# A change to a kernel

A Trainium2 kernel in raw Bass. Each change is traced through the code before it is run; then its result is given, and at the end why.

## The inputs

From the reference program:

~~~python
D_MODEL = 2048
BATCH = 1
SEQ = 128
DEPTH = 1
DEC_BATCH = 1
DEC_SEQ = 512
PAST_LEN = 128
GRID_W = 64
MIX_WIDTH = D_MODEL
GLA_WIDTH = MIX_WIDTH // 2
POOL_WIDTH = MIX_WIDTH - GLA_WIDTH
GLA_HEADS = 4
GLA_DV = GLA_WIDTH // GLA_HEADS
GLA_DK = GLA_DV // 2
GLA_KEY_WIDTH = GLA_HEADS * GLA_DK
GLA_GATE_RANK = 16
GLA_GATE_TEMP = 16.0
GLA_CHUNK = 64
POOL_WINDOWS = (2, 4, 8, 16)
POOL_GROUPS = len(POOL_WINDOWS)
POOL_GROUP_DIM = POOL_WIDTH // POOL_GROUPS
D_FF = ((8 * D_MODEL + 2) // 3 + 255) // 256 * 256
ALPHA = (2 * DEPTH) ** 0.25
BETA = (8 * DEPTH) ** -0.25
LN_EPS = 1e-5
Q_OFF = 0
K_OFF = Q_OFF + GLA_KEY_WIDTH
V_OFF = K_OFF + GLA_KEY_WIDTH
G_OFF = V_OFF + GLA_WIDTH
AF_OFF = G_OFF + GLA_WIDTH
AB_OFF = AF_OFF + GLA_GATE_RANK
P_OFF = AB_OFF + GLA_GATE_RANK
IN_WIDTH = P_OFF + POOL_WIDTH
kernel_name = 'hymba_gla_pool_dit_step'
_drawn_inputs = setup_inputs
def setup_inputs(seed: int = 0) -> dict:
    key = jax.random.key(seed)
    ks = jax.random.split(key, 22)
    nrm = lambda k, shape, s: jax.random.normal(k, shape, jnp.float32) * s
    return {
        'x_prompt': nrm(ks[0], (BATCH, SEQ, D_MODEL), 1.0),
        'x_sample': nrm(ks[1], (DEC_BATCH, DEC_SEQ, D_MODEL), 1.0),
        'state_gla': nrm(ks[2], (DEPTH, 2, DEC_BATCH, GLA_HEADS, GLA_DK, GLA_DV), 0.5),
        'c': nrm(ks[3], (DEC_BATCH, D_MODEL), 1.0),
        'c_ctx': nrm(ks[4], (D_MODEL,), 1.0),
        'ln_in_g': 1.0 + nrm(ks[5], (D_MODEL,), 0.05),
        'ln_in_b': nrm(ks[6], (D_MODEL,), 0.02),
        'w_ada': nrm(ks[7], (DEPTH, D_MODEL, 6 * D_MODEL), 0.5 * D_MODEL ** -0.5),
        'b_ada': nrm(ks[8], (DEPTH, 6 * D_MODEL), 0.02),
        'w_in': nrm(ks[9], (DEPTH, D_MODEL, IN_WIDTH), D_MODEL ** -0.5),
        'w_a2': nrm(ks[10], (DEPTH, 2, GLA_GATE_RANK, GLA_KEY_WIDTH), GLA_GATE_RANK ** -0.5),
        'b_a': nrm(ks[11], (DEPTH, 2, GLA_KEY_WIDTH), 0.5),
        'gla_norm_g': 1.0 + nrm(ks[12], (DEPTH, GLA_WIDTH), 0.05),
        'w_pool': nrm(ks[13], (DEPTH, POOL_GROUPS, POOL_GROUP_DIM, POOL_GROUP_DIM), POOL_GROUP_DIM ** -0.5),
        'pool_scale': 1.0 + nrm(ks[14], (DEPTH, POOL_WIDTH), 0.1),
        'w_out': nrm(ks[15], (DEPTH, MIX_WIDTH, D_MODEL), BETA * MIX_WIDTH ** -0.5),
        'ln1_g': 1.0 + nrm(ks[16], (DEPTH, D_MODEL), 0.05),
        'ln1_b': nrm(ks[17], (DEPTH, D_MODEL), 0.02),
        'w_gu': nrm(ks[18], (DEPTH, D_MODEL, 2 * D_FF), D_MODEL ** -0.5),
        'w_down': nrm(ks[19], (DEPTH, D_FF, D_MODEL), BETA * D_FF ** -0.5),
        'ln2_g': 1.0 + nrm(ks[20], (DEPTH, D_MODEL), 0.05),
        'ln2_b': nrm(ks[21], (DEPTH, D_MODEL), 0.02),
    }
def setup_inputs(seed=0):
    import zlib
    import numpy as np
    out = dict(_drawn_inputs(seed))
    spreads = {}
    factors = {'state_gla': 8.0,
     'gla_norm_g': 21.546,
     'pool_scale': 5.799,
     'ln1_b': 2.814,
     'ln2_b': 2.772}
    for name, (base, spread) in spreads.items():
        noise = np.random.default_rng([zlib.crc32(name.encode()), seed]).standard_normal(out[name].shape)
        drawn = base * np.exp(spread * noise) if base else spread * noise
        out[name] = __import__('jax').numpy.asarray(drawn.astype(out[name].dtype))
    for name, factor in factors.items():
        out[name] = (out[name] * factor).astype(out[name].dtype)
    return out
~~~

## The kernel

This version passes the check below. Parts that the changes do not touch are left out, as marked.

~~~python
import numpy as np
import concourse.bass as bass
from concourse import mybir
F32 = mybir.dt.float32
F32R = mybir.dt.float32r
U32 = mybir.dt.uint32
ALU = mybir.AluOpType
ACT = mybir.ActivationFunctionType
P = 128
D = 2048
KT = D // P
N_PROMPT, N_SAMPLE = 128, 512
# ... lines 13 to 34 left out
SC, SH = 0, 1
V_OFF, G_OFF, A_OFF, P_OFF = 1024, 2048, 3072, 3104
K_ARR = 2 * RANK + 1
def unit_plan():
# ... lines 39 to 42 left out
    def gate(h):
        return [("g", h, 0, G_OFF + h * DV), ("g", h, 1, G_OFF + h * DV + P)]
    plan += head(0)
    for h in range(1, HEADS):
        plan += gate(h - 1) + head(h)
    plan += [("p", j // 2, j % 2, P_OFF + j * P) for j in range(8)]
    plan += gate(HEADS - 1)
    return plan
PLAN = unit_plan()
assert len(PLAN) == N_IN
# ... lines 53 to 74 left out
W_U, W_MIX = 0, 10240
W_ROWS = (12800, 10240)
X_FIRST, S_TMP = 10240, 15360
D_RAW = 10240
DG = 4
N_DG = FB // DG
N_DOWN = 5 * N_DG
LAST_A, LAST_B = 3 * N_DG, 4 * N_DG
TAIL = 3
def down_unit(j):
    b, g = divmod(j, N_DG)
    return min(b, 3), g, ((0, TT), (0, TAIL), (TAIL, TT))[max(0, b - 2)]
HK = KT // 2
VER = HK * HALF
QUAD = HK * P
B11, B21, B22, T2, T3, T4, T1, B12 = range(8)
X_SLOT = {B21: 0, B22: 2, T2: 1, T3: 3}
SLOT_AFTER = (B21, T2, B22, T3)
PLAIN = 2
N_PLAIN, ITEMS = 8 * PLAIN, 6 * PLAIN
N_PROD = N_PLAIN + 7 * (FB - PLAIN)
N_ITEM = N_PROD - N_PLAIN + ITEMS
A11, A12, A21, A22, S1 = range(5)
W_OF = (A11, A12, A12, A11, A21, A22, S1)
PLAIN_Q = (A11, A21, A12, A22)
PLAIN_PAIR, PLAIN_HALF = (0, 1, 1, 0), (0, 0, 1, 1)
PLAIN_BANK = ((1, 2), (3, 4), (5, 6), (7, 0))
TURN_V, TURN_S = (0, 6), (7, 3, 7, 5)
def turn_bank_s(a):
    return TURN_S[a % 2 + (0 if a < HK else 2)]
def turned_of(engine, a):
    if a < 4:
        return (a if engine == "v" else 4 + a), 0
    if a < HK:
        return HK + (a - 4 if engine == "v" else a), 0
    return (a - HK if engine == "v" else a), 1
def prod_of(n):
    return PLAIN + (n - N_PLAIN) // 7, (n - N_PLAIN) % 7
LOW = 16384
PRO_ROW, PRO_TMP = 0, 1024
H_SCORE, H_ROW = 0, 2048
H_CARRY = 640
F_A, F_B, F_SIL, F_HF = 0, 640, 960, 1280
G_GATE, G_BIAS, G_LN = 0, 1024, 1536
HIGH = 2560
STEP = 2048
SECTIONS = ((1, SC), (0, SH))
FIRST_STEPS = 32
RING = 2
ADA = [(2, "row", 0), (4, "col", SC), (3, "col", SH), (5, "row", 1)]
X_AFTER = {0: 2, 1: 3, 2: 4}
UNIT_AFTER = {7: 0, 8: 1, 11: 2, 31: 3}
TURN_AFTER = {0: (0,), 1: (1,), 2: (2, 3), 3: (4,)}
FIRST_SLOT = (0, 1, 2, 3, 4, 5, 6, 7, 0, 1, 2, 5, 6, 7, 8, 0, 1, 2, 9, 6, 7, 8, 1, 6, 2, 9, 7, 8, 2, 9, 7, 8)
N_FIRST = 10
EARLY = 3
# ... lines 131 to 137 stand in the diff
        gap = [[], [], [], []]
        steps.append([n, gap])
    def put(n, quarter, *items):
        n, quarter = n + quarter // 4, quarter % 4
        steps[n][1][quarter].extend(items)
# ... lines 143 to 170 stand in the diff
            flat.append(("main", n, quarter))
# ... lines 172 to 181 stand in the diff
        uses = []
        for c in need.get(kind, ""):
            x = "AB".index(c)
            uses.append((x, used[x]))
            used[x] += 1
        out.append((kind, a, b, uses))
    fills.extend(used)
    return out
FILLS = []
SCHEDULE = add_pairs(make_schedule(), FILLS)
USES = {(kind, a, b): uses for kind, a, b, uses in SCHEDULE}
def stage_uses():
    out = []
    for kind, a, b, _ in SCHEDULE:
        if kind == "evac" and PLAN[a][0] in "vg":
            out.append((PLAN[a][0],) + PLAN[a][1:3])
        if kind == "poolmm":
            out += [("y", a, 0), ("y", a, 1)]
    return out
STAGE = stage_uses()
STAGE_AT = {key: i for i, key in enumerate(STAGE)}
def spills_before(i, slot):
    return sum(1 for k in range(i) if k % 2 == slot and STAGE[k][0] != "v")
def chunk_order(d):
    pr, sa = list(range(P_CH)), list(range(P_CH, NCH))
    return (pr, sa) if d == 0 else (pr[::-1], sa[::-1])
def state_slot(d):
    pr, sa = chunk_order(d)
    slots = {pr[1]: 0}
    slots.update({c: 1 + j for j, c in enumerate(sa)})
    return slots
def outer_col(i):
    return (i % 2) * 512 + (i % 4 // 2) * 256
FINAL = 9
def backbone(nc, x_all, state_gla, w_ada, w_in_b, wa2, w_pool_l, w_out, w_gu_b, w_down, consts,
             vecs, rcnt, rows, y_all, new_state):
    xn_d = nc.dram_tensor("normed_scratch", (TT, P, D), F32, kind="Internal").ap()
    hid_d = nc.dram_tensor("hidden_scratch", (FB, P, T), F32, kind="Internal").ap()
    mix_d = nc.dram_tensor("mixed_scratch", (KT, P, T), F32, kind="Internal").ap()
    gs_d = nc.dram_tensor("silu_g_scratch", (8, P, T), F32, kind="Internal").ap()
    mod_d = nc.dram_tensor("gates_scratch", (2, 2, D), F32, kind="Internal").ap()
    x_t = x_all.rearrange("(t p) d -> t p d", p=P)
    y_t = y_all.rearrange("(t p) d -> t p d", p=P)
    w_ada_v = w_ada.rearrange("(m k p) (g q c) -> g q m p k c", p=P, k=4, g=6, q=4)
    w_out_v = w_out.rearrange("(kg k p) (nb c) -> nb kg p k c", kg=4, k=4, p=P, nb=4)
    w_down_v = w_down.rearrange("(g k p) (nb c) -> nb g p k c", g=N_DG, k=DG, p=P, nb=4)
    perm = nc.alloc_sbuf_tensor("perm", [P, N_PERM], F32)
    with nc.sbuf_tensor("x_raw", [P, 2 * KT * T], F32) as x_raw:
        pass
    x_hi = nc.alloc_sbuf_tensor("x_hi", [P, KT, T], F32R)
    x_lo = nc.alloc_sbuf_tensor("x_lo", [P, KT, T], F32R)
    raw_w = nc.alloc_sbuf_tensor("raw_w", [P, 2, UNIT], F32)
    w_hi = nc.alloc_sbuf_tensor("w_hi", [P, 2, UNIT], F32R)
    w_lo = nc.alloc_sbuf_tensor("w_lo", [P, 2, UNIT], F32R)
    with nc.sbuf_tensor("low", [P, LOW], F32) as low:
        pass
# ... lines 238 to 328 left out
        at = F_HF + T * (b % 2) + HALF * half
# ... lines 330 to 374 left out
    state_in = sem("state_in")
    scanned = sem("scanned")
    final_state = sem("final_state")
    state_out = sem("state_out")
# ... lines 379 to 452 left out
        at = TAIL * P if j >= LAST_B else 0
# ... lines 454 to 456 left out
    def hid_raw(j):
        slot = lo(D_RAW + DG * T * (j % 2), DG * T).rearrange("p (k c) -> p k c", k=DG)
        return slot[:, :, hid_cols(j)[1]]
# ... lines 460 to 463 left out
    def scan_index(h, d):
        return 2 * h + d
# ... lines 466 to 470 left out
    def _(sp):
# ... lines 472 to 490 left out
        def load_ada(i):
# ... lines 492 to 496 left out
            sp.dma_start(ring_slot(i), w_ada_v[ADA[a // 4][0], a % 4, i % 4]).then_inc(ada_in[i % RING], 16)
# ... lines 498 to 510 left out
        for kind, a, b, uses in SCHEDULE:
            g = scan_index(a, b)
            if kind == "main" and b == 2 and a < 2:
                continue
# ... lines 515 to 518 left out
            elif kind == "ada":
                i = 4 * a + b
                if i + RING < ADA_STEPS:
                    load_ada(i + RING)
            elif kind == "row_store":
                x, k = USES["adasum", a, 0][0]
                sp.wait_ge(drained[x], k + 1)
                sp.dma_start(mod_d[ADA[a // 4][2], :, (a % 4) * 512:(a % 4) * 512 + 512],
                             high[0:2, H_ROW:H_ROW + 512]).then_inc(row_out, 16)
            elif kind == "wa":
                if a:
                    x, k = USES["gate", a - 1, 1][0]
# ... lines 531 to 533 left out
            elif kind == "state":
                if g:
                    for x, k in USES["mix", (g - 1) // 2, (g - 1) % 2]:
                        sp.wait_ge(filled[x], k + 1)
                sp.dma_start(lo(L_ST + 256, 256), state_gla[b, a]).then_inc(state_in, 16)
            elif kind == "final":
                sp.wait_ge(final_state, g + 1)
                sp.dma_start(new_state[b, a], lo(L_ST + FINAL * 256, 256)).then_inc(state_out, 16)
# ... lines 542 to 545 left out
            elif kind == "main" and b == 3 and PLAN[a][0] == "p" and PLAN[a][2] == 0:
                g = PLAN[a][1]
                if g:
                    for x, k in USES["poolmm", g - 1, 0]:
                        sp.wait_ge(filled[x], k + 1)
                else:
                    sp.wait_ge(ada_used, ADA_STEPS)
# ... lines 553 to 580 left out
        for x, k in USES["poolmm", 3, 0]:
# ... lines 582 to 584 left out
        for i in range(2, N_OUT):
# ... lines 586 to 588 left out
            if i == 3:
# ... lines 590 to 594 left out
                sp.wait_ge(state_out, 16 * 2 * HEADS)
# ... lines 596 to 699 left out
    def _(pool):
# ... lines 701 to 707 left out
        pool.wait_ge(ada_used, ADA_STEPS)
# ... lines 709 to 730 left out
    def _(act):
# ... lines 732 to 797 left out
            return ap[:, half * HALF:(half + 1) * HALF]
        def stage_slot(i):
            return lo(L_STAGE + (i % 2) * T, T)
        def stage_free(i):
            if i < 2:
                return
            key = STAGE[i - 2]
            if key[0] == "v":
                x, k = USES[("vT",) + key[1:]][0]
                act.wait_ge(filled[x], k + 1)
            else:
                act.wait_ge(spilled[i % 2], 16 * spills_before(i - 1, i % 2))
        def evac(n):
            kind, h, j, _ = PLAN[n]
            act.wait_ge(unit_used, n + 1)
            if n == 0:
                act.wait_ge(h_split, KT)
            if kind == "a":
                for half in range(2):
                    ins = nc.scalar.activation(half_of(low[0:2 * RANK, L_AT:L_AT + T], half),
                                               ps[0:2 * RANK, main_bank(n, half), 0:HALF], ACT.Copy)
                ins.then_inc(zin_evac, 1)
            elif kind in "qk":
                if h:
                    act.wait_ge(qe_done, 2 * h)
                    act.wait_ge(ke_done, 2 * h)
                dst = lo(L_Q if kind == "q" else L_K, T)
                for half in range(2):
                    ins = nc.scalar.activation(half_of(dst, half), zin(n, half), ACT.Copy,
                                               scale=DK ** -0.5 if kind == "q" else 1.0)
                ins.then_inc(zin_evac, 1)
            elif kind == "v":
                i = STAGE_AT["v", h, j]
                stage_free(i)
                for half in range(2):
                    ins = nc.scalar.activation(half_of(stage_slot(i), half), zin(n, half), ACT.Copy)
                ins.then_inc(zin_evac, 1)
            elif kind == "g":
                i = STAGE_AT["g", h, j]
                stage_free(i)
                for half in range(2):
                    ins = nc.scalar.activation(half_of(stage_slot(i), half), zin(n, half), ACT.Silu)
                ins.then_inc(zin_evac, 1)
                act.wait_ge(zin_evac, n + 1)
                act.dma_start(gs_d[2 * h + j], stage_slot(i)).then_inc(spilled[i % 2], 16)
            else:
                act.wait_ge(pads_zero, 1)
                jj = 2 * h + j
                if jj:
                    act.wait_ge(pooled, jj)
                grid = lo(L_PA + PPR, ROWS * PROW).rearrange("p (r c) -> p r c", r=ROWS)
                first = (HALF - N_PROMPT) // GRID_W
                nc.scalar.activation(lo(L_PA + PAD, N_PROMPT), zin(n, 0)[:, 0:N_PROMPT], ACT.Copy)
                nc.scalar.activation(grid[:, 0:first, PAD:PAD + GRID_W],
                                     zin(n, 0)[:, N_PROMPT:HALF].rearrange("p (r c) -> p r c", c=GRID_W),
                                     ACT.Copy)
                nc.scalar.activation(grid[:, first:ROWS, PAD:PAD + GRID_W],
# ... lines 855 to 861 stand in the diff
                    split_in(a + 3 if a < 2 else a + 2)
            elif kind == "vT":
                x, k = uses[0]
                if a and b == 0:
                    for xx, kk in USES["mix", a - 1, 1]:
                        act.wait_ge(filled[xx], kk + 1)
                act.wait_ge(filled[x], k + 1)
                nc.scalar.activation(tiles(lo(L_V, TT * DV), DV)[:, :, b * P:(b + 1) * P],
                                     tiles(pair(x)), ACT.Copy).then_inc(drained[x], 1)
            elif kind == "gate":
                x, k = uses[0]
                e = lo(L_E, T)
                act.wait_ge(gate_split, g + 1)
                nc.scalar.activation(e, pair(x), ACT.Abs).then_inc(drained[x], 1)
                act.wait_ge(drained[x], k + 1)
                link(nc.scalar.activation(e, e, ACT.Exp, scale=-1.0))
                nc.scalar.activation(e, e, ACT.Ln, bias=1.0).then_inc(softplus, 1)
            elif kind == "cum":
                act.wait_ge(bdiff, g + 1)
                nc.scalar.activation(cols(C_DEC, NCH), cols(C_BL, NCH), ACT.Exp, scale=GATE_SCALE)
                nc.scalar.activation(lo(L_E, T), lo(L_LA, T), ACT.Exp, scale=GATE_SCALE).then_inc(expb, 1)
                nc.scalar.activation(lo(L_E3, T), lo(L_E3, T), ACT.Exp, scale=GATE_SCALE).then_inc(expd, 1)
                act.wait_ge(qe_done, g + 1)
                nc.scalar.activation(lo(L_E, T), lo(L_LA, T), ACT.Exp, scale=-GATE_SCALE).then_inc(expn, 1)
            elif kind == "score":
                x, k = uses[1]
                act.wait_ge(filled[x], k + 1)
                act.wait_ge(expn, g + 1)
                nc.scalar.activation(lo(L_LA, T), pair(x), ACT.Copy).then_inc(drained[x], 1)
            elif kind == "square":
                for x, k in USES["mix", a, 1]:
                    act.wait_ge(drained[x], k + 1)
                nc.scalar.activation(lo(L_E, 2 * T), lo(L_O, 2 * T), ACT.Square).then_inc(squared, 1)
            elif kind == "norm":
                x, k = uses[0]
                act.wait_ge(filled[x], k + 1)
                nc.scalar.activation(lo(L_LA, T), pair(x), ACT.Ln, scale=1.0 / DV,
                                     bias=cols(C_EPS, 1)).then_inc(drained[x], 1)
                act.wait_ge(drained[x], k + 1)
                nc.scalar.activation(lo(L_LA, T), lo(L_LA, T), ACT.Exp, scale=-0.5).then_inc(rms_done, 1)
            elif kind == "poolmm":
                for blk, (x, k) in enumerate(uses):
                    i = STAGE_AT["y", a, blk]
                    stage_free(i)
                    act.wait_ge(filled[x], k + 1)
                    nc.scalar.activation(stage_slot(i), pair(x), ACT.Copy,
                                         scale=vec(V_PSC + 2 * a + blk, 1)).then_inc(drained[x], 1)
                    act.wait_ge(drained[x], k + 1)
                    act.dma_start(mix_d[8 + 2 * a + blk], stage_slot(i)).then_inc(spilled[i % 2], 16)
            elif kind == "adarow":
                act.wait_ge(ada_used, 4 * a + 4)
                rows_out = sum(1 for i in range(a) if ADA[i // 4][1] == "row")
                if a and ADA[(a - 1) // 4][1] == "row":
                    act.wait_ge(row_out, 16 * rows_out)
                elif a:
                    xx, kk = USES["adacol", a - 1, 0][0]
                    act.wait_ge(filled[xx], kk + 1)
                nc.scalar.activation(high[:, H_ROW:H_ROW + 512], ps[:, 3, :], ACT.Copy).then_inc(ada_row, 1)
            elif kind == "adasum":
                x, k = uses[0]
# ... lines 922 to 1085 left out
    def _(dve):
# ... lines 1087 to 1104 left out
        def affine(t, tile, gain, shift, done, n):
            dve.wait_ge(normed, n)
            link(nc.vector.tensor_tensor(tile, tile, gain, ALU.mult))
            nc.vector.tensor_tensor(tile, tile, shift, ALU.add).then_inc(done, 1)
# ... lines 1109 to 1118 left out
        def add_bias(i, q, dst, src, done):
            bias = b_ada_col[:, i, 4 * q:4 * q + 4].unsqueeze(2).to_broadcast([P, 4, 2])
            nc.vector.tensor_tensor(dst, src, bias, ALU.add).then_inc(done, 1)
# ... lines 1122 to 1134 left out
        def split_tile(src, k, done):
            link(nc.vector.tensor_copy(x_hi[:, k, :], src))
            nc.vector.tensor_tensor(x_lo[:, k, :], src, x_hi[:, k, :].bitcast(F32),
                                    ALU.subtract).then_inc(done, 1)
# ... lines 1139 to 1148 left out
                add_bias(section, q, mod_col[:, section, 4 * q:4 * q + 4, :],
                         ps[:, 6 + g, 0:8].rearrange("p (k c) -> p k c", c=2), mod_cols)
            dve.wait_ge(mod_cols, 2 * q + 2)
            fold_norm(V_LNIN, 4 * q, 4)
            if q == 0:
                split_rest(0)
            for k in range(4 * q, 4 * q + 4):
                dve.wait_ge(h_tmp, k + 1)
                split_tile(high[:, PRO_TMP + (k % 2) * T:PRO_TMP + (k % 2) * T + T], k, h_split)
            if q == 0:
                split_rest(1)
        def pool_tile(grp, j):
            w = WINDOWS[grp]
            jj = 2 * grp + j
            out = lo(L_POOLED + j * T, T)
            rc = lo(L_RC, T)
            pa, pb, pc = L_PA, L_PB, L_PC
            if jj >= 2:
                for x, k in USES["poolmm", grp - 1, 0]:
                    dve.wait_ge(filled[x], k + 1)
            if j == 0:
                dve.wait_ge(pool_in, 32 * (grp + 1))
            src, n, s, dst = lo(pa, PPR), PPR, 1, pb
            while s < w:
                n -= s
                link(nc.vector.tensor_tensor(lo(dst, n), src[:, 0:n], src[:, s:s + n], ALU.add))
                src, dst, s = lo(dst, n), (pc if dst == pb else pb), 2 * s
            at = PAD - w // 2
            link(nc.vector.tensor_tensor(out[:, 0:N_PROMPT], src[:, at:at + N_PROMPT],
                                         rc[:, 0:N_PROMPT], ALU.mult))
            nc.vector.tensor_tensor(out[:, 0:N_PROMPT], out[:, 0:N_PROMPT], lo(pa + PAD, N_PROMPT),
                                    ALU.subtract)
            grid = lo(pa + PPR, ROWS * PROW).rearrange("p (r c) -> p r c", r=ROWS)
            src, n, s, dst = grid, PROW, 1, pb
            while s < w:
                n -= s
                nxt = lo(dst, ROWS * PROW).rearrange("p (r c) -> p r c", r=ROWS)
                link(nc.vector.tensor_tensor(nxt[:, :, 0:n], src[:, :, 0:n], src[:, :, s:s + n], ALU.add))
                src, dst, s = nxt, (pc if dst == pb else pb), 2 * s
            run = lo(dst, ROWS * GRID_W).rearrange("p (r c) -> p r c", r=ROWS)
            link(nc.vector.tensor_copy(run[:, 0, :], src[:, 0, at:at + GRID_W]))
            for r in range(1, ROWS):
                link(nc.vector.tensor_tensor(run[:, r, :], run[:, r - 1, :], src[:, r, at:at + GRID_W],
                                             ALU.add))
            o2 = out[:, N_PROMPT:T].rearrange("p (r c) -> p r c", r=ROWS)
            up = min(w // 2 - 1, ROWS - 1)
            if up:
                nc.vector.tensor_copy(o2[:, ROWS - up:ROWS, :],
                                      run[:, ROWS - 1:ROWS, :].to_broadcast([P, up, GRID_W]))
            link(nc.vector.tensor_copy(o2[:, 0:ROWS - up, :], run[:, up:ROWS, :]))
            off = w // 2 + 1
            if off < ROWS:
                link(nc.vector.tensor_tensor(o2[:, off:ROWS, :], o2[:, off:ROWS, :],
                                             run[:, 0:ROWS - off, :], ALU.subtract))
            link(nc.vector.tensor_tensor(out[:, N_PROMPT:T], out[:, N_PROMPT:T], rc[:, N_PROMPT:T],
                                         ALU.mult))
# ... lines 1205 to 1211 stand in the diff
                x, k = uses[0]
                grp = a // 4
                slot = ADA[grp][2]
                dve.wait_ge(filled[x], k + 1)
                q = a % 4
                add_bias(2 + slot, q, mod_col[:, slot, 4 * q:4 * q + 4, :],
                         pair(x, 8).rearrange("p (k c) -> p k c", c=2), drained[x])
            elif kind == "gate":
                x, k = uses[0]
                dve.wait_ge(filled[x], k + 1)
                if heads_normed:
                    dve.wait_ge(o_normed, 2 * heads_normed)
                nc.vector.tensor_scalar(lo(L_LA, T), pair(x), 0.0, None, ALU.min).then_inc(gate_split, 1)
                dve.wait_ge(gate_split, g + 1)
                dve.wait_ge(softplus, g + 1)
                nc.vector.tensor_tensor(lo(L_LA, T), lo(L_LA, T), lo(L_E, T),
                                        ALU.subtract).then_inc(la_ready, 1)
                dve.wait_ge(la_ready, g + 1)
                dve.wait_ge(carry_set, 2)
                for half in range(2):
                    la = scan_order(lo(L_LA + HALF * half, HALF), b)
                    ins = nc.vector.tensor_tensor_scan(la, carry, la, 0.0, ALU.mult, ALU.add)
                ins.then_inc(summed, 1)
            elif kind == "cum":
                dve.wait_ge(summed, g + 1)
                at = CHUNK - 1 if b == 0 else 0
                bt = tiles(lo(L_LA, T), CHUNK)
                link(nc.vector.tensor_copy(cols(C_BL, NCH).unsqueeze(2), bt[:, :, at:at + 1]))
                nc.vector.tensor_tensor(tiles(lo(L_E3, T), CHUNK),
                                        cols(C_BL, NCH).unsqueeze(2).to_broadcast([P, NCH, CHUNK]),
                                        bt, ALU.subtract).then_inc(bdiff, 1)
                dve.wait_ge(expb, g + 1)
                nc.vector.tensor_tensor(lo(L_QE, T), lo(L_Q, T), lo(L_E, T), ALU.mult).then_inc(qe_done, 1)
                dve.wait_ge(expd, g + 1)
                nc.vector.tensor_tensor(lo(L_E3, T), lo(L_K, T), lo(L_E3, T), ALU.mult).then_inc(kd_done, 1)
                dve.wait_ge(expn, g + 1)
                nc.vector.tensor_tensor(lo(L_KE, T), lo(L_K, T), lo(L_E, T), ALU.mult).then_inc(ke_done, 1)
            elif kind == "score":
                (xa, ka), (xb, kb) = uses
                dve.wait_ge(filled[xa], ka + 1)
                dve.wait_ge(filled[xb], kb + 1)
                masked = lo(L_E3, T) if b else high[:, H_SCORE:H_SCORE + T]
                link(nc.vector.memset(masked, 0.0))
                mask = tri(b).bitcast(U32).unsqueeze(1).to_broadcast([P, TT, P])
                nc.vector.copy_predicated(tiles(masked), mask, tiles(pair(xa))).then_inc(drained[xa], 1)
                if b:
# ... lines 1258 to 1273 stand in the diff
                    up = pair(x, 1024)[:, at:at + 256]
                    decay = cols(C_DEC + c, 1)
                    if i == 0:
                        ins = nc.vector.tensor_copy(st(0), up)
                    elif i == 1:
                        ins = nc.vector.scalar_tensor_tensor(st(FINAL), st(0), decay, up, ALU.mult, ALU.add)
                    else:
                        ins = nc.vector.scalar_tensor_tensor(st(i), st(i - 1), decay, up, ALU.mult, ALU.add)
                    if i == 1:
                        ins.then_inc(final_state, 1)
                    elif i % 4 == 3 or i == len(order) - 1:
                        ins.then_inc(drained[x], 1)
                        dve.wait_ge(drained[x], k + 1)
                    else:
                        link(ins)
            elif kind == "mix":
                for dv, (x, k) in enumerate(uses):
                    o = lo(L_O + dv * T, T)
                    dve.wait_ge(filled[x], k + 1)
                    if b == 0:
                        if a:
                            dve.wait_ge(o_out, 16 * a)
                        nc.vector.tensor_copy(o[:, CHUNK:T], pair(x)[:, CHUNK:T]).then_inc(drained[x], 1)
                    else:
                        xx, kk = USES["mix", a, 0][dv]
                        dve.wait_ge(drained[xx], kk + 1)
                        nc.vector.tensor_copy(o[:, 0:CHUNK], pair(x)[:, 0:CHUNK])
                        nc.vector.tensor_tensor(o[:, CHUNK:T], o[:, CHUNK:T], pair(x)[:, CHUNK:T],
                                                ALU.add).then_inc(drained[x], 1)
            elif kind == "norm":
                dve.wait_ge(rms_done, a + 1)
                for dv in range(2):
                    o = lo(L_O + dv * T, T)
                    nc.vector.scalar_tensor_tensor(o, o, vec(V_NORM + 2 * a + dv, 1), lo(L_LA, T),
                                                   ALU.mult, ALU.mult).then_inc(o_normed, 1)
                heads_normed += 1
            elif kind == "pool":
                n = [i for i, p in enumerate(PLAN) if p[:3] == ("p", a, b)][0]
                dve.wait_ge(zin_evac, n + 1)
                pool_tile(a, b)
        n_in = [0, 0]
        for i in range(KT):
            kt = KG_ORDER[i // 4] * 4 + i % 4
            if i == KT - 4:
                dve.wait_ge(unit_used, N_IN)
            elif i % 4 == 0:
                dve.wait_ge(last_part, i // 4 + 1)
            base = W_MIX + (i % 2) * 2 * T
            n_in[i % 2] += 32 if kt < 8 else 16
            dve.wait_ge(mix_in[i % 2], n_in[i % 2])
            if kt < 8:
                link(nc.vector.tensor_tensor(lo(base, T), lo(base, T), lo(base + T, T), ALU.mult))
            split_tile(lo(base, T), kt, mix_split)
            if i in (5, 9, 13):
                split_rest(N_IN + 1 + (i - 5) // 4)
        def prod_rest(n):
# ... lines 1330 to 1333 left out
        xa, ka = USES["adacol", 11, 0][0]
# ... lines 1335 to 1337 left out
        def evac_out(nb, t):
            i = TT * nb + t
            gate = gate_row(nb, 0 if t == 0 else 1)
# ... lines 1341 to 1346 left out
            link(nc.vector.tensor_tensor(acc, acc, gate, ALU.mult))
# ... lines 1348 to 1612 left out
    def _(pe):
# ... lines 1614 to 1625 left out
        def ada_step(bank, tile, m, done):
# ... lines 1627 to 1629 left out
            ins.then_inc(done, 1)
        def main_part(n, b):
            part = KG_ORDER[b] if n == N_IN - 1 else b
            for half in range(2):
                for k in range(4 * part, 4 * part + 4):
                    first, last = b == 0 and k % 4 == 0, b == 3 and k % 4 == 3
                    wh = w_part(0, n)[:, k * P:(k + 1) * P]
                    wl = w_part(1, n)[:, k * P:(k + 1) * P]
                    out = ps[:, main_bank(n, half), 0:HALF]
                    xh = x_hi[:, k, half * HALF:(half + 1) * HALF]
                    xl = x_lo[:, k, half * HALF:(half + 1) * HALF]
                    if n < EARLY and half == 0:
                        pe.wait_ge(h_split, k + 1)
                    if n >= EARLY and first:
                        i = 2 * (n - EARLY) + half
                        pe.wait_ge(zin_evac, 1 if i < 2 else 2 if i == 2 else 4 + (i - 3) // 2)
                    mm(out, wh, xh, start=first, stop=False)
                    mm(out, wh, xl, start=False, stop=False)
                    ins = mm(out, wl, xh, start=False, stop=last)
            if b == 3:
                ins.then_inc(unit_used, 1)
            elif n == N_IN - 1:
                ins.then_inc(last_part, 1)
        def first_cols(i):
            pe.wait_ge(mod_rows, i + 1)
            pe.wait_ge(sums_ready, 1)
            for k in range(4):
                c = PRO_ROW + 512 * (i % 2) + k * P
                ins = mm(ps[:, 6 + i % 2, 2 * k:2 * k + 2], high[:, c:c + P], group_sum,
                         start=True, stop=True)
            ins.then_inc(mod_turned, 1)
        used = [0] * N_FIRST
        for i in range(FIRST_STEPS):
            n = FIRST_SLOT[i]
            used[n] += 1
            q, m = i // 8, i % 4
            pe.wait_ge(first_in[n], 16 * used[n])
            if m == 0 and i >= 8:
                pe.wait_ge(mod_cols, i // 4 - 1)
            ada_step(6 + i // 4 % 2, first_slot(n), m, first_used)
            for t in TURN_AFTER.get(i, ()):
                turn_x(t)
            if i % 8 == 4:
                first_cols(i // 4 - 1)
            elif i % 8 == 7:
                first_cols(i // 4)
            if q and i % 8 in (2, 5, 7):
                u = (2, 5, 7).index(i % 8)
                pe.wait_ge(split_done, u + 1)
                main_part(u, q - 1)
        for u in range(EARLY):
            main_part(u, 3)
        def pair_mm(x, n, c, w, rhs, start, stop, **kw):
            return mm(pair(x, 1024)[:, c:c + n], w, rhs, start=start, stop=stop, **kw)
        def take(x, k):
            if k:
                pe.wait_ge(drained[x], k)
# ... lines 1687 to 1693 stand in the diff
                if a >= EARLY:
                    main_part(a, b)
            elif kind == "ada":
                i = 4 * a + b
                if i == 0:
                    pe.wait_ge(zin_evac, 2)
                elif b == 0:
                    pe.wait_ge(ada_row, a)
                pe.wait_ge(ada_in[i % RING], 16 * (i // RING + 1))
                ada_step(3, ring_slot(i), b, ada_used)
            elif kind == "vT":
                x, k = uses[0]
                n = [i for i, p in enumerate(PLAN) if p[:3] == ("v", a, b)][0]
                pe.wait_ge(zin_evac, n + 1)
                take(x, k)
                src = L_STAGE + (STAGE_AT["v", a, b] % 2) * T
                for t in range(TT):
                    ins = nc.tensor.transpose(pair(x)[:, t * P:(t + 1) * P], lo(src + t * P, P), ident)
                ins.then_inc(filled[x], 1)
            elif kind == "gate":
                x, k = uses[0]
                pe.wait_ge(zin_evac, 1)
                pe.wait_ge(ones_row, 1)
                pe.wait_ge(wa_in, 16 * (a + 1))
                take(x, k)
                for c, n in ((0, 512), (512, T - 512)):
                    ins = pair_mm(x, n, c, low[0:K_ARR, L_WA + b * P:L_WA + (b + 1) * P],
                                  low[0:K_ARR, L_AT + c:L_AT + c + n], True, True)
                ins.then_inc(filled[x], 1)
            elif kind == "score":
                (xa, ka), (xb, kb) = uses
                pe.wait_ge(kd_done, g + 1)
                take(xb, kb)
                for t in range(TT):
                    ins = nc.tensor.transpose(pair(xb)[:, t * P:(t + 1) * P], lo(L_E3 + t * P, P), ident)
                ins.then_inc(filled[xb], 1)
                pe.wait_ge(ke_done, g + 1)
                take(xa, ka)
# ... lines 1732 to 1738 stand in the diff
                    pe.wait_ge(drained[xv], kv + 1)
# ... lines 1740 to 1746 stand in the diff
                    t = c // 2
                    ins = pair_mm(x, 256, outer_col(i), low[r:r + CHUNK, L_LA + t * P:L_LA + (t + 1) * P],
                                  low[r:r + CHUNK, L_V + t * DV:L_V + (t + 1) * DV], True, True)
                    if i % 4 == 3 or i == len(order) - 1:
                        ins.then_inc(filled[x], 1)
            elif kind == "mix":
# ... lines 1753 to 1759 stand in the diff
                    for t in range(TT):
                        inter = [c for c in (2 * t, 2 * t + 1) if c in slots]
                        if b:
                            ins = pair_mm(x, P, t * P, lo(L_V + t * DV + dv * P, P), lo(L_E3 + t * P, P),
                                          True, False, skip_group_check=True)
                        for c in inter:
                            ins = pair_mm(x, CHUNK, c * CHUNK, lo(L_ST + slots[c] * 256 + dv * P, P),
                                          lo(L_QE + c * CHUNK, CHUNK), b == 0, b == 0 or c == inter[-1],
                                          skip_group_check=True)
                    ins.then_inc(filled[x], 1)
            elif kind == "norm":
                x, k = uses[0]
                pe.wait_ge(squared, a + 1)
                take(x, k)
                for c, n in ((0, 512), (512, T - 512)):
                    for dv in range(2):
                        ins = pair_mm(x, n, c, ones, lo(L_E + dv * T + c, n), dv == 0, dv == 1)
                ins.then_inc(filled[x], 1)
            elif kind == "poolmm":
                pe.wait_ge(pooled, 2 * a + 2)
                pe.wait_ge(pool_in, 32 * (a + 1))
                for blk, (x, k) in enumerate(uses):
                    take(x, k)
                    for c, n in ((0, 512), (512, T - 512)):
                        for c2 in range(2):
                            ins = pair_mm(x, n, c, lo(L_WP + c2 * 256 + blk * P, P),
                                          lo(L_POOLED + c2 * T + c, n), c2 == 0, c2 == 1)
                    ins.then_inc(filled[x], 1)
            elif kind == "adasum":
                x, k = uses[0]
                pe.wait_ge(ada_row, a + 1)
                take(x, k)
                mm(pair(x, 512)[0:2, :], group_sum, high[:, H_ROW:H_ROW + 512],
                   start=True, stop=True).then_inc(filled[x], 1)
            elif kind == "adacol":
                x, k = uses[0]
                pe.wait_ge(ada_row, a + 1)
                take(x, k)
                for kk in range(4):
                    ins = mm(pair(x, 8)[:, 2 * kk:2 * kk + 2], high[:, H_ROW + kk * P:H_ROW + (kk + 1) * P],
                             group_sum, start=True, stop=True)
                ins.then_inc(filled[x], 1)
        pe.wait_ge(zin_evac, N_IN)
        for x in range(2):
            pe.wait_ge(drained[x], FILLS[x])
        for nb in range(4):
            for kg in range(4):
                u = N_IN + 4 * nb + kg
                s = (u - 1) % 2
                pe.wait_ge(split_done, u + 1)
                for t in range(TT):
                    i = TT * nb + t
                    if kg == 0 and i >= 7:
                        pe.wait_ge(out_evac, i - 6)
                    for k in range(4):
                        kt = KG_ORDER[kg] * 4 + k
# ... lines 1816 to 1852 left out
        def product(out, w, v, n, first, last):
            for k in range(HK):
# ... lines 1855 to 1866 left out
                ins = mm(out, wl, version(v, 0, k), start=False, stop=last and k == HK - 1)
# ... lines 1868 to 1958 left out
def kernel(x_prompt, x_sample, state_gla, c, c_ctx, ln_in_g, ln_in_b, w_ada, b_ada, w_in, w_a2, b_a,
# ... lines 1960 to 1967 left out
    def col(v):
# ... lines 1969 to 1973 left out
    vecs = np.concatenate(
        [col(gla_norm_g[0]), col(pool_scale[0]), col(ln_in_g), col(ln_in_b), col(ln1_g[0]), col(ln1_b[0]),
         col(b6[1]), col(b6[0]), col(b6[4]), col(b6[3]),
         np.stack([col(c_ctx), col(c[0])], axis=2).reshape(P, 2 * KT)], axis=1)
# ... lines 1978 to 2000 left out
    args["y_all"] = nc.dram_tensor("y_all", (T, D), F32, kind="ExternalOutput").ap()
    args["new_state"] = nc.dram_tensor("new_state", (2, HEADS, DK, DV), F32, kind="ExternalOutput").ap()
    backbone(nc, **args)
    got = run_bass_kernel_spmd(nc, [arrays], core_ids=[0]).results[0]
    y, state = got["y_all"], got["new_state"]
    return y[None, :N_PROMPT], y[None, N_PROMPT:], state[None, :, None]
~~~

## The check

Each version is built for the chip and then run in the instruction-level simulator with its race detector on. The run must end, and the outputs must be finite and agree with the reference within bounds. A version can fail by a data race, a semaphore race, a deadlock, NaN or inf, wrong values, a read of memory that it has not written, or a refusal by the build. The simulator fills memory that was never written with NaN and refuses most reads of bytes that still belong to an earlier tile.

## Change 1, to the kernel above

~~~diff
--- before.py
+++ after.py
@@ -131,7 +131,7 @@
 W_THIRD = 12288
 N_ADA = 16
 ADA_STEPS = 4 * N_ADA
-ADA_FROM, ADA_TO = 12, 92
+SLOT, INNER = ("slot", 0, 0), ("slot", 1, 0)
 def make_schedule():
     steps = []
     for n, (kind, h, j, _) in enumerate(PLAN):
@@ -143,28 +143,19 @@
     where = {(k, h, j): n for n, (k, h, j, _) in enumerate(PLAN)}
     for h in range(HEADS):
         after_k = 4 * (where["k", h, 0] + 1)
-        for at, item in ((1, ("wa", h, 0)), (2, ("state", h, 0)), (4, ("gate", h, 0)),
-                         (5, ("vT", h, 0)), (6, ("cum", h, 0)), (8, ("score", h, 0)),
-                         (9, ("vT", h, 1)), (10, ("outer", h, 0)), (12, ("mix", h, 0)),
-                         (12, ("gate", h, 1)), (14, ("state", h, 1)), (14, ("final", h, 0)),
-                         (15, ("cum", h, 1)), (17, ("score", h, 1)), (20, ("outer", h, 1)),
-                         (23, ("mix", h, 1)), (24, ("final", h, 1)), (25, ("square", h, 0)),
+        for at, item in ((1, ("wa", h, 0)), (2, ("state", h, 0)), (2, SLOT), (4, ("gate", h, 0)), (4, SLOT),
+                         (6, ("vT", h, 0)), (6, SLOT), (6, ("cum", h, 0)), (8, ("score", h, 0)), (8, SLOT),
+                         (10, ("vT", h, 1)), (10, SLOT), (12, ("outer", h, 0)), (12, INNER), (12, ("outer9", h, 0)),
+                         (14, ("mix", h, 0)), (14, SLOT), (14, ("gate", h, 1)), (14, ("final", h, 0)),
+                         (15, ("cum", h, 1)), (16, ("state", h, 1)), (16, SLOT), (18, ("score", h, 1)), (18, SLOT),
+                         (21, ("outer", h, 1)), (21, INNER), (21, ("outer9", h, 1)),
+                         (24, ("mix", h, 1)), (24, SLOT), (24, ("final", h, 1)), (25, ("square", h, 0)),
                          (26, ("norm", h, 0)), (29, ("o_store", h, 0))):
             put(0, after_k + at, item)
     for j in range(8):
         put(where["p", j // 2, j % 2], 4, ("pool", j // 2, j % 2))
     for g in range(4):
         put(where["p", g, 1], 7, ("poolmm", g, 0))
-    for i in range(ADA_STEPS):
-        at = ADA_FROM + i * (ADA_TO - ADA_FROM) // ADA_STEPS
-        put(0, at, ("ada", i // 4, i % 4))
-        if i % 4 == 3:
-            put(0, at, ("adarow", i // 4, 0))
-            if ADA[i // 16][1] == "col":
-                put(0, at + 1, ("adacol", i // 4, 0))
-            else:
-                put(0, at + 1, ("adasum", i // 4, 0))
-                put(0, at + 2, ("row_store", i // 4, 0))
     flat = []
     for n, gap in steps:
         for quarter in range(4):
@@ -172,10 +163,33 @@
             if quarter == 3:
                 flat.append(("evac", n, 0))
             flat.extend(gap[quarter])
-    return flat
+    return with_modulation(flat)
+def with_modulation(flat):
+    out, done, behind = [], 0, []
+    for item in flat:
+        if item not in (SLOT, INNER):
+            out.append(item)
+            continue
+        last = None
+        if done < ADA_STEPS:
+            out += [("ada", done // 4, done % 4), ("ada", done // 4, done % 4 + 1)]
+            done += 2
+            last = done // 4 - 1 if done % 4 == 0 else None
+        if item == SLOT:
+            for a in behind:
+                if ADA[a // 4][1] == "col":
+                    out.append(("adacol", a, 0))
+                else:
+                    out += [("adasum", a, 0), ("row_store", a, 0)]
+            behind = []
+        if last is not None:
+            out.append(("adarow", last, 0))
+            behind.append(last)
+    assert done == ADA_STEPS and not behind
+    return out
 def add_pairs(flat, fills):
     used = [0, 0]
-    need = {"gate": "A", "score": "AB", "outer": "ABA", "mix": "AB", "norm": "A",
+    need = {"gate": "A", "score": "AB", "outer": "AB", "outer9": "A", "mix": "AB", "norm": "A",
             "vT": "B", "poolmm": "AB", "adasum": "B", "adacol": "A"}
     out = []
     for kind, a, b in flat:
@@ -855,7 +869,7 @@
                                      zin(n, 1).rearrange("p (r c) -> p r c", c=GRID_W),
                                      ACT.Copy).then_inc(zin_evac, 1)
         for kind, a, b, uses in SCHEDULE:
-            g = scan_index(a, b) if kind in ("gate", "cum", "score", "outer", "mix") else 0
+            g = scan_index(a, b) if kind in ("gate", "cum", "score", "outer", "outer9", "mix") else 0
             if kind == "evac":
                 evac(a)
                 if a != 2:
@@ -1205,7 +1219,7 @@
             nc.vector.tensor_tensor(o2, o2, grid[:, :, PAD:PAD + GRID_W], ALU.subtract).then_inc(pooled, 1)
         heads_normed = 0
         for kind, a, b, uses in SCHEDULE:
-            g = scan_index(a, b) if kind in ("gate", "cum", "score", "outer", "mix") else 0
+            g = scan_index(a, b) if kind in ("gate", "cum", "score", "outer", "outer9", "mix") else 0
             if kind == "main" and b == 0 and a and a != 2:
                 split_rest(3 if a == 1 else a + 1)
             elif kind == "adacol":
@@ -1258,16 +1272,19 @@
                     dve.wait_ge(drained[xa], ka + 1)
                     nc.vector.tensor_tensor(masked, masked, high[:, H_SCORE:H_SCORE + T],
                                             ALU.add).then_inc(scores_summed, 1)
-            elif kind == "outer":
+            elif kind in ("outer", "outer9"):
                 pr, sa = chunk_order(b)
                 order = pr + sa[:-1]
                 def st(i):
                     return lo(L_ST + 256 * i, 256)
-                if g:
-                    dve.wait_ge(state_out, 16 * g)
-                dve.wait_ge(state_in, 16 * (g + 1))
+                if kind == "outer":
+                    if g:
+                        dve.wait_ge(state_out, 16 * g)
+                    dve.wait_ge(state_in, 16 * (g + 1))
                 for i, c in enumerate(order):
-                    x, k = uses[i // 4]
+                    if (i < 8) != (kind == "outer"):
+                        continue
+                    x, k = uses[i % 8 // 4]
                     if i % 4 == 0:
                         dve.wait_ge(filled[x], k + 1)
                     at = outer_col(i)
@@ -1687,7 +1704,7 @@
             elif x == 0:
                 pe.wait_ge(zin_evac, EARLY)
         for kind, a, b, uses in SCHEDULE:
-            g = scan_index(a, b) if kind in ("gate", "cum", "score", "outer", "mix") else 0
+            g = scan_index(a, b) if kind in ("gate", "cum", "score", "outer", "outer9", "mix") else 0
             if kind == "main":
                 if b == 0:
                     pe.wait_ge(split_done, a + 1)
@@ -1732,7 +1749,7 @@
                 for t in range(TT):
                     ins = pair_mm(xa, P, t * P, lo(L_KE + t * P, P), lo(L_QE + t * P, P), True, True)
                 ins.then_inc(filled[xa], 1)
-            elif kind == "outer":
+            elif kind in ("outer", "outer9"):
                 xs, ks = USES["score", a, b][1]
                 pe.wait_ge(drained[xs], ks + 1)
                 for xv, kv in (USES["vT", a, 0][0], USES["vT", a, 1][0]):
@@ -1740,7 +1757,9 @@
                 pr, sa = chunk_order(b)
                 order = pr + sa[:-1]
                 for i, c in enumerate(order):
-                    x, k = uses[i // 4]
+                    if (i < 8) != (kind == "outer"):
+                        continue
+                    x, k = uses[i % 8 // 4]
                     if i % 4 == 0:
                         take(x, k)
                     r = CHUNK * (c % 2)
@@ -1753,7 +1772,7 @@
                 slots = state_slot(b)
                 if b:
                     pe.wait_ge(scores_summed, a + 1)
-                for xo, ko in USES["outer", a, b]:
+                for xo, ko in USES["outer", a, b] + USES["outer9", a, b]:
                     pe.wait_ge(drained[xo], ko + 1)
                 for dv, (x, k) in enumerate(uses):
                     take(x, k)
~~~

### Trace

1. Hunks in order.
 - `ADA_FROM, ADA_TO` goes; `SLOT` and `INNER` markers appear.
 - Per-head list: `vT`, `outer`, `mix`, `gate` 1, `state` 1, `score` 1 and others move by 1 or 2 quarters, `outer9` is added, `final` 0 now precedes `state` 1.
 - The fixed placement of `ada`, `adarow`, `adacol`, `adasum`, `row_store` is replaced by `with_modulation`.
 - `need`: `outer` is "AB", `outer9` is "A" (pairs A and B, `filled`, `drained`).
 - The `g` lists on ACT, DVE and PE gain `outer9`.
 - DVE and PE outer loops are split at i = 8 (`L_ST`, `final_state`, `state_in`, `state_out`).
 - PE `mix` waits on both outer items.

2. Does the marker count satisfy `assert done == ADA_STEPS and not behind`? SLOT stands at offsets 2, 4, 6, 8, 10, 14, 16, 18, 24, INNER at 12 and 21: 11 per head, 44 in all. Each places 2 steps, so 64 steps need 32 markers. Markers are 1-11, 12-22, 23-33, 34-44 by head. Marker 32 is head 2's offset 21, an INNER; it emits steps 62 and 63 and `adarow` 15. Marker 33 is the SLOT at offset 24 and flushes it. Both halves of the assert hold. `done % 4 + 1` is at most 3, since `done` is even.

3. Order inside a marker. Markers 1 and 2 give ada(0,0), (0,1), then (0,2), (0,3), adarow 0. Marker 3 gives ada(1,0), (1,1), adasum 0, row_store 0. The INNER markers among the first 32 are 6, 10, 17, 21, 28, 32. At 17, adarow 7 (marker 16) is pending; 17 emits ada(8,0), (8,1), and 18 emits ada(8,2), (8,3), adacol 7, adarow 8. Two pending rows never meet. Every summary still precedes the next `adarow`.

4. Can `adarow` overwrite `H_ROW` early? ACT waits `ada_used` at 4a+4, then `row_out` at 16 times the earlier rows, or `filled` of the previous `adacol`. For a = 1 it is `row_out` 16, from row_store 0, earlier in SP's order. For a = 4 it is 64, the four stores done. For a = 8 it is adacol 7's fill. SP at row_store needs `drained` of adasum, which precedes it. No wait points forward.

5. Bank 3. PE at (a,0) waits `ada_row` at a, incremented by the ACT read `ps[:, 3, :]`. Marker 3 puts ada(1,0) before adasum 0, but adasum reads `H_ROW`, not bank 3. The accumulation over b = 0..3 shares bank 3 with nothing between: outer items write `pair(x, 1024)`. The first `ada` is at quarter after_k + 2. The plan lines for a head are left out; with `k` of head 0 at unit 2 that is quarter 14, and `pe.wait_ge(zin_evac, 2)` guards it anyway.

6. The ada ring. At item i SP loads i+2; slot i % 2 was read by step i. Two adjacent steps need `ada_in[0]` and `ada_in[1]` at the same multiple of 16, and from the second marker on both loads were issued at the preceding marker. The body of `load_ada` before its DMA is left out, but its index order is unchanged: 0 to 63.

7. The split outer. `order` is `pr + sa[:-1]`; T is 640 and chunks are 64, so 2 + 7 = 9 entries.
 - `outer`: i = 0..3 use `uses[0]` (A), i = 4..7 use `uses[1]` (B). PE increments `filled` at i = 3 and 7; DVE increments `drained` at 3 and 7 and waits.
 - `outer9`: i = 8 gives 8 % 8 // 4 = 0, so `uses[0]`, the new A use. `i % 4 == 0` makes PE take and DVE wait `filled`; `i == len(order) - 1` makes both increment. `outer_col(8)` is 0 on both engines.
 One fill and one drain per use, as `add_pairs` counts.

8. Is `st(7)` complete before the i = 8 read? At i = 7 `ins.then_inc(drained[x], 1)` is followed by `dve.wait_ge(drained[x], k + 1)`. The Trainium skill's vector page warns that the DRAIN alone does not protect a same-engine read; this semaphore wait does. Skipping `state_in` in `outer9` is harmless, since `outer` passed it and i = 8 reads no loaded state.

9. Can PE overwrite pair A for i = 8 while DVE reads i = 0..3? `take(x, k)` waits `drained[A]` at k, which includes group 0. An INNER emits only `ada` and `adarow`, so no other A or B use falls between.

10. Does `mix` start before `st(8)` is written? It waits over `USES["outer", a, b] + USES["outer9", a, b]`, three pairs, the last being i = 8's drain. The two lists concatenate.

11. `state` (h,1) after `final` (h,0). SP's `final` waits `final_state` g+1, from outer i = 1 at offset 12. `state` at 16 waits `filled` of both mix (h,0) uses at 14, so slot 1 is no longer read; DVE's own read at i = 2 drained before that mix. `outer` (h,1) at 21 waits `state_out` 16g and `state_in` 16(g+1), both issued earlier. Neither DMA semaphore has a second DMA in flight at its wait.

12. Stage slots. The v1 unit evacuates at offset 7, the first g unit at 11, the second at 15. For heads 0 to 2 the first g needs vT(h,0), at 6; the second needs vT(h,1), now at 10, still before 15. `evac` of q (h+1) at 19 needs `qe_done` 2(h+1), from `cum` (h,1) at 15. The next `mix` (h+1,0) needs `o_out`, issued at next-head offset 5, before 14.

13. Does `L_LA` survive until i = 8 is multiplied? PE reads `L_LA` in `outer9`; its next writer is `gate` (h,1) on DVE, behind `filled` of the gate fill that PE issues after `outer9` and `mix`. The tensor engine page says MATMULs complete in program order, so that fill covers the read. For the next head, `norm` writes `L_LA` only after its own PE fill.

14. Inserted `adacol`/`adasum` next to `gate`. In a SLOT after `gate`, adacol takes A. PE waits `drained[A]`, incremented by ACT's Abs, which waits `gate_split`, so both readers are past. DVE's adacol drains after `filled`. ACT's adasum body is left out; its place after PE's fill and before `row_store` is unchanged.

15. Head 3 meets the pool units. With p units starting at 23, pool(0,0) sits at 96, which is offset 12, so it now precedes mix(3,0) instead of following it. Evac of unit 23 at 95 now precedes outer(3,0). Do pool buffers share bytes with scan buffers? The `L_` addresses are left out. The reordered items read `L_LA`, `L_V`, `L_ST`, `L_QE`, all used again by direction 1 while pool tiles run at 100 and 104, so the new neighbourhood adds no new kind of overlap. `pads_zero` and the `p` loads wait `ADA_STEPS`, now reached at quarter 81, before 92. poolmm(0) at 103 lies between score(3,1) at 102 and outer(3,1) at 105, and pair counts come from the same list on all engines.

16. Cross-engine waits. SP, ACT, DVE and PE each walk one `SCHEDULE`, and every printed wait names a same or earlier item, so no cycle appears. Any left-out use of a third `USES["outer", ...]` entry cannot be seen; the printed users are all updated.

17. Weighing: the riskiest new access is the i = 8 outer product into pair A and its read of `st(7)`. It is closed by `take(x, k)`, by the `drained` wait at i = 7, and by the extended wait in `mix`. No fault was found; the forecast is a pass, with the left-out lines as the remaining doubt.

Verdict before the run: it passes the check (chance of passing: 88 in 100).

### Result

The version passed the check. It also gave the right result on a Trainium2 chip.

## Why change 1 passed

A near version deadlocked:

~~~text
DeadlockException: Deadlock detected!
simulate(): machine quiescent with 8 timeline(s) still parked — deadlock:
  Core 0: PE is stuck at I-8741 (EventSemaphore, just before kernel.py:1745): kd_done (Sem157) is 0 and must be >= 1. Nothing found on this core adds to it.
  Core 0: PL is stuck at I-1290 (Memset, kernel.py:723): ada_used (Sem177) is 6 and must be >= 64. PE I-8758 (Matmult, kernel.py:1645) would add 1, but comes 15 instructions after I-8741, where PE is stuck; 57 more instructions would add to it.
[cut]
~~~

From that version to this one:

~~~diff
--- before.py
+++ after.py
@@ -145,8 +145,8 @@
         after_k = 4 * (where["k", h, 0] + 1)
         for at, item in ((1, ("wa", h, 0)), (2, ("state", h, 0)), (2, SLOT), (4, ("gate", h, 0)), (4, SLOT),
-                         (6, ("vT", h, 0)), (6, SLOT), (8, ("score", h, 0)), (8, SLOT),
+                         (6, ("vT", h, 0)), (6, SLOT), (6, ("cum", h, 0)), (8, ("score", h, 0)), (8, SLOT),
                          (10, ("vT", h, 1)), (10, SLOT), (12, ("outer", h, 0)), (12, INNER), (12, ("outer9", h, 0)),
                          (14, ("mix", h, 0)), (14, SLOT), (14, ("gate", h, 1)), (14, ("final", h, 0)),
-                         (16, ("state", h, 1)), (16, SLOT), (18, ("score", h, 1)), (18, SLOT),
+                         (15, ("cum", h, 1)), (16, ("state", h, 1)), (16, SLOT), (18, ("score", h, 1)), (18, SLOT),
                          (21, ("outer", h, 1)), (21, INNER), (21, ("outer9", h, 1)),
                          (24, ("mix", h, 1)), (24, SLOT), (24, ("final", h, 1)), (25, ("square", h, 0)),
~~~

The retyped item list is easiest to break by losing an item that feeds later waits. SP, ACT, DVE and PE each walk one `SCHEDULE`, and an item like `cum`, which no printed line looks up in `USES`, disappears from all of them without a build error when it is missing. PE's `score` branch opens with `pe.wait_ge(kd_done, g + 1)`. The only printed increment of `kd_done` is in DVE's `cum` branch, after ACT's `cum` branch has added to `expd`. Here `(6, ("cum", h, 0))` precedes `(8, ("score", h, 0))`, and `(15, ("cum", h, 1))` precedes `(18, ("score", h, 1))`.

The near version lacks exactly those two entries. PE stops with `kd_done` at 0 and 1 needed, and the message says nothing on the core adds to it. `ada_used` is 6 because three SLOT markers (offsets 2, 4 and 6) placed two steps each before the first `score`. The remaining 58 increments lie behind PE's stop, so Pool's wait for 64 is a consequence. The deciding rule comes from the code and the message: a wait needs an increment that is issued.

The split outer product also holds: `take(x, k)` guards pair A, the `drained` wait at i = 7 covers `st(7)`, and `mix` waits on the `outer` and `outer9` uses.

The trace in hindsight. The forecast was right. Step 16 carried it: one shared schedule, with no cycle among the waits. Its claim that every printed wait names a same or earlier item is false, though. At `main` quarter 3 of unit p(g,0), SP waits for `filled` of `poolmm` g-1, which `put(where["p", g, 1], 7, ...)` places in that same quarter, after the `main` and `evac` items. No printed wait of that `poolmm` needs a later SP item, and the change leaves this wait as it was, so no cycle forms. The trace used `cum` (h,1) for `qe_done` in step 12, but never tied `cum` to the `kd_done` and `ke_done` waits of `score`, which the near version exposes.

Step 12 is false for head 3: "the first g unit at 11, the second at 15". `gate(HEADS - 1)` comes after the eight p units, so those g units are 31 and 32, evacuated at quarters 127 and 131, offsets 43 and 47 from 84. Both vT items still come earlier.

Steps 5, 6, 14 and 15 leaned partly on left-out lines. The pass settles the simulator side of the pool and scan overlap and of a left-out third outer use; the chip result was also right.

To carry over. When a change retypes a shared schedule list, check for every item's wait that the increment of its semaphore is still issued and does not itself need anything that comes behind that wait, here `cum` before `score` for both directions.
